# A change to a kernel

A Trainium2 kernel in Tile for eight cores. Each change is traced through the code before it is run; then its result is given, and at the end why.

## The inputs

From the reference program:

~~~python
D_MODEL = 2048
BATCH = 1
SEQ = 256
DEPTH = 1
D_CONV = D_MODEL // 2
CONV_WIDTH = 3
N_HEADS = 16
N_KV_HEADS = 4
HEAD_DIM = 64
D_ATTN = N_HEADS * HEAD_DIM
D_KV = N_KV_HEADS * HEAD_DIM
WINDOW = 128
BLOCK = 128
ROPE_THETA = 10000.0
N_BRANCH = 2
D_FF = 5632
EPS = 1e-6
SPLIT_SIZES = (D_CONV, D_CONV, D_CONV, D_ATTN, D_KV, D_KV, D_MODEL, D_MODEL)
SPLIT_POINTS = tuple(int(p) for p in np.cumsum(SPLIT_SIZES)[:-1])
D_IN_PROJ = int(sum(SPLIT_SIZES))
kernel_name = "hybrid_gated_shortconv_swa_convffn"
_drawn_inputs = setup_float32
def setup_float32(seed: int = 0) -> dict:
    key = jax.random.key(0)
    ks = jax.random.split(key, 16)
    f32 = jnp.float32
    def nrm(k, shape, fan_in):
        return jax.random.normal(k, shape, f32) * (fan_in ** -0.5)
    x = jax.random.normal(ks[0], (BATCH, SEQ, D_MODEL), f32)
    return {
        "x": x,
        "norm_mix_g": 1.0 + 0.02 * jax.random.normal(ks[1], (DEPTH, D_MODEL), f32),
        "w_in": nrm(ks[2], (DEPTH, D_MODEL, D_IN_PROJ), D_MODEL),
        "b_gate": 0.02 * jax.random.normal(ks[3], (DEPTH, N_BRANCH * D_MODEL), f32),
        "conv_a_w": nrm(ks[4], (DEPTH, CONV_WIDTH, D_CONV), CONV_WIDTH),
        "w_out_a": nrm(ks[5], (DEPTH, D_CONV, D_MODEL), D_CONV),
        "sink_logits": 0.5 * jax.random.normal(ks[6], (DEPTH, N_HEADS), f32),
        "w_o_attn": nrm(ks[7], (DEPTH, D_ATTN, D_MODEL), D_ATTN),
        "w_mix_out": nrm(ks[8], (DEPTH, D_MODEL, D_MODEL), D_MODEL),
        "norm_ffn_g": 1.0 + 0.02 * jax.random.normal(ks[9], (DEPTH, D_MODEL), f32),
        "ffn_w_up": nrm(ks[10], (DEPTH, D_MODEL, 2 * D_FF), D_MODEL),
        "ffn_conv_w": nrm(ks[11], (DEPTH, CONV_WIDTH, 2 * D_FF), CONV_WIDTH),
        "ffn_conv_b": 0.02 * jax.random.normal(ks[12], (DEPTH, 2 * D_FF), f32),
        "ffn_w_down": nrm(ks[13], (DEPTH, D_FF, D_MODEL), D_FF),
        "norm_final_g": 1.0 + 0.02 * jax.random.normal(ks[14], (D_MODEL,), f32),
    }
def setup_float32(seed=0):
    import zlib
    import numpy as np
    out = dict(_drawn_inputs(seed))
    spreads = {}
    factors = {'norm_mix_g': 2.88,
     'b_gate': 8.0,
     'sink_logits': 64.0,
     'norm_ffn_g': 12.908,
     'ffn_conv_b': 13.439,
     'norm_final_g': 7.759}
    for name, (base, spread) in spreads.items():
        noise = np.random.default_rng([zlib.crc32(name.encode()), seed]).standard_normal(out[name].shape)
        drawn = base * np.exp(spread * noise) if base else spread * noise
        out[name] = __import__('jax').numpy.asarray(drawn.astype(out[name].dtype))
    for name, factor in factors.items():
        out[name] = (out[name] * factor).astype(out[name].dtype)
    return out
def setup_inputs():
    return {k: jnp.asarray(v).astype(jnp.bfloat16) for k, v in setup_float32(0).items()}
~~~

## The kernel

This version passes the check below. Parts that the changes do not touch are left out, as marked.

~~~python
import numpy as np
import ml_dtypes
from concourse import mybir, bass
from concourse.libnrt import get_dma_mask_from_physical, logical_to_physical_core_id, PhysicalAddress
F32 = mybir.dt.float32
BF = mybir.dt.bfloat16
OP = mybir.AluOpType
AF = mybir.ActivationFunctionType
AX = mybir.AxisListType
RG = [list(range(8))]
P = 128
T = 256
EPS = 1e-6
FF = 5632
FC = 704
def input_shard_spec():
    c = ("core_a", "core_b", "hbm")
    return {
        "w_out_a": (None, None, c),
        "w_o_attn": (None, None, c),
        "w_mix_out": (None, None, c),
        "ffn_w_down": (None, None, c),
        "norm_ffn_g": (None, c),
        "norm_final_g": (c,),
        "conv_a_w": (None, None, c),
        "sink_logits": (None, c),
    }
def _consts():
    ident = np.eye(P, dtype=np.float32)
# ... lines 30 to 44 left out
def kernel(tc, ins, outs):
    nc = tc.nc
    PE, DVE, ACT, POOL, SP = nc.tensor, nc.vector, nc.scalar, nc.gpsimd, nc.sync
    out = outs[0][0]
    x = ins["x"][0].rearrange("(h p) d -> p h d", p=P)
    win = ins["w_in"][0].rearrange("(k p) n -> p k n", p=P)
# ... lines 51 to 58 left out
    def sync_dep(a, b):
        tc.add_manual_dep(
            a.ins, b.ins.name,
            mybir.DependencyInfo(mybir.DependencyClass.Sync, mybir.DependencyReason.DATA),
            reason="pace",
        )
# ... lines 65 to 71 left out
    ):
        z_1 = rp.tile([P, 2, T], BF, name="z_1")
        z_2 = rp.tile([P, 2, T], BF, name="z_2")
        kv = rp.tile([P, T], BF, name="kv")
        r_conv = rp.tile([P, 8, T], BF, name="r_conv")
        r_att = rp.tile([P, 8, T], BF, name="r_att")
        r_m = [rp.tile([P, 8, T], BF, name=f"r_m{j}") for j in range(2)]
        r_h = [rp.tile([P, 8, T], BF, name=f"r_h{j}") for j in range(2)]
        r_ss = rp.tile([P, 8, 2], F32, name="r_ss")
        r_act = [rp.tile([P, 8, T], BF, name=f"r_act{i}") for i in range(5)]
        r_a5 = rp.tile([64, 8, T], BF, name="r_a5")
        r_f = [rp.tile([P, 8, T], BF, name=f"r_f{i}") for i in range(2)]
        r_fs = [rp.tile([P, 8, 1], F32, name=f"r_fs{i}") for i in range(2)]
# ... lines 85 to 88 left out
        ):
            sem_i = iter(cc.sems)
            def bcast(dst, src):
                s = next(sem_i)
                inc = cc.remote_dma_broadcast_einops(dst[:], src, remote_sem=s, repeat="R p f -> S p R f")
                cc.wait_inc(s, inc, acquire=[dst[:]])
            def pair_swap(dst_of, src_own, src_peer):
                s = next(sem_i)
                for arm in tc.SwitchCoreId([mybir.EngineType.Pool], n=256):
                    r = arm.logical % 8
                    me = arm.pa.phys
                    other = logical_to_physical_core_id(arm.logical - r + (r ^ 1), arm.node_id_4, trn_type="TRN2")
                    mask = get_dma_mask_from_physical(me, other)
                    tr = []
                    for who, half, src in ((other, 0x00ff, src_peer(r % 2)), (me, 0xff00, src_own(r % 2))):
                        pa_ = PhysicalAddress.from_phys(who)
                        tr.append(bass.RemoteDMATransfer(
                            dma_engine_mask=mask & half, src=src,
                            dsts=[bass.Dst(dst_of(r % 2), rid=pa_.rid, pnc=pa_.pnc, write_sem=s.sem)],
                        ))
                    cc.remote_dma_fused(tr)
                return s
            xt = sp.tile([P, 2, 2048], BF, name="xt", tag="xt")
            ident = sp.tile([P, P], BF, name="ident")
            prow_g = sp.tile([16, P], BF, name="prow_g")
            prow = sp.tile([9, P], BF, name="prow")
            dum = sp.tile([P, 512], BF, name="dum", tag="hhi")
            DVE.memset(dum[:], 0.0)
            def warm(n):
                ps = pm.tile([P, 512], F32, name="warm_ps", tag="m")
                for _ in range(n):
                    PE.matmul(ps[:], dum[:, 0:P], dum[:], start=True, stop=True)
            warm(6)
            def xload(c):
                ACT.dma_start(out=xt[:, :, 512 * c:512 * c + 512], in_=x[:, :, 512 * c:512 * c + 512])
            xload(0)
            ACT.dma_start(out=ident[:], in_=ident_d[:])
            for c in range(1, 4):
                xload(c)
            POOL.dma_start(out=prow_g[:], in_=ins["norm_mix_g"][0].rearrange("(k p) -> k p", p=P))
            mhalf = sp.tile([P, 2], F32, name="mhalf")
            POOL.memset(mhalf[:], -0.5)
            cvp = sp.tile([P, T + 2], F32, name="cvp")
            POOL.memset(cvp[:], 0.0)
            spid = SP.partition_id()
            w_1 = wp.tile([P, 16, T], BF, name="w_1", tag="w_1")
            off1 = (spid // 2) * 256 + (spid % 2) * 2048 + 1024
            wdmas = []
            for c in range(4):
                wdmas.append(SP.dma_start(out=w_1[:, 4 * c:4 * c + 4], in_=win[:, 4 * c:4 * c + 4, bass.ds(off1, 256)]))
            def wload(dst, src, after=None):
                d = SP.dma_start(out=dst, in_=src)
                sync_dep(d, wdmas[-2])
                if after is not None:
                    sync_dep(d, after)
                wdmas.append(d)
                return d
            w_kv = wp.tile([P, 16, 64], BF, name="w_kv", tag="w_kv")
            wload(w_kv[:], win[:, :, bass.ds((spid // 2) * 64 + (spid % 2) * 256 + 4096, 64)])
            w_2 = wp.tile([P, 16, T], BF, name="w_2", tag="w_2")
            off2 = (spid // 2) * 256 - (spid % 2) * 2048 + 2048
            cst = sp.tile([P, 1152], BF, name="cst")
            for c in range(2):
                wload(w_2[:, 8 * c:8 * c + 8], win[:, 8 * c:8 * c + 8, bass.ds(off2, 256)])
                if c == 0:
                    SP.dma_start(out=cst[:], in_=const_d[:])
            snk = sp.tile([P, 2], BF, name="snk")
            SP.dma_start(out=snk[:], in_=ins["sink_logits"][0].partition_broadcast(P))
            SP.dma_start(out=prow[0:2, :], in_=ins["norm_ffn_g"][0].rearrange("(k p) -> k p", p=P))
            SP.dma_start(out=prow[6:9, :], in_=ins["conv_a_w"][0])
            for a in range(2):
                SP.dma_start(
                    out=prow[2 + 2 * a:4 + 2 * a, :],
                    in_=ins["b_gate"][0, bass.ds(spid * 256 + 2048 * a, 256)].rearrange("(k p) -> k p", p=P),
                )
            rot = cst[:, 0:128]
# ... lines 165 to 167 left out
            xo = sp.tile([P, 2, T], BF, name="xo", tag="xo")
            w_g = [wp.tile([P, 16, T], BF, name=f"w_g{a}", tag=f"w_g{a}") for a in range(2)]
            def gload(a, kh, after=None):
                wload(w_g[a][:, 8 * kh:8 * kh + 8], win[:, 8 * kh:8 * kh + 8, bass.ds(spid * 256 + 4608 + 2048 * a, 256)], after)
            w_oa = wp.tile([P, 8, T], BF, name="w_oa", tag="w_oa")
            w_ob = wp.tile([P, 8, T], BF, name="w_ob", tag="w_ob")
            w_mx = wp.tile([P, 16, T], BF, name="w_mx")
            w_u = wp.tile([P, 2, 16, FC], BF, name="w_u")
            gfb = sp.tile([P, T], BF, name="gfb")
            def uload(a, kh, lo, hi, after=None):
                wload(
                    w_u[:, a, 8 * kh:8 * kh + 8, lo:hi],
                    wup[:, 8 * kh:8 * kh + 8, bass.ds(spid * FC + FF * a + lo, hi - lo)], after,
                )
            ss = sp.tile([P, 2, 4], F32, name="ss")
            xT = sp.tile([P, 16, T], BF, name="xT", tag="xT")
            prm = sp.tile([P, 25], F32, name="prm")
            prmg_ps = pm.tile([P, 16], BF, name="prmg_ps", tag="m")
            acc1 = [pa.tile([P, 512], F32, name="acc", tag="acc")[:, 0:T] for _ in range(2)]
            for c in range(4):
                tps = pm.tile([P, 4, T], BF, name="tps", tag="m")
# ... lines 189 to 198 left out
                for h in range(2):
                    junk = tp.tile([P, 512], BF, name="junk", tag="t")
                    ACT.activation(out=junk[:], in_=xt[:, h, 512 * c:512 * c + 512], func=AF.Square, accum_out=ss[:, h, c:c + 1])
                if c > 0:
                    for j in range(2):
                        for k in range(4 * c - 4, 4 * c):
                            PE.matmul(acc1[j], w_1[:, k, j * P:(j + 1) * P], xT[:, k, :], start=(k == 0), stop=False)
            for j in range(2):
                for k in range(12, 16):
                    PE.matmul(acc1[j], w_1[:, k, j * P:(j + 1) * P], xT[:, k, :], start=False, stop=(k == 15))
            s_1 = sp.tile([P, 2, T], BF, name="s_1", tag="hlo")
            for j in range(2):
                cp1 = ACT.copy(out=s_1[:, j, :], in_=acc1[j])
            gload(0, 0, cp1)
            sem_1 = pair_swap(lambda p_: z_1[:, p_], lambda p_: s_1[:, p_], lambda p_: s_1[:, 1 - p_])
            def rstd_from(ss_ap, nm):
                s2 = sp.tile([P, 2], F32, name=nm + "_s")
                DVE.tensor_reduce(out=s2[:], in_=ss_ap, axis=AX.X, op=OP.add)
                s3 = sp.tile([P, 2], F32, name=nm + "_t")
                DVE.tensor_scalar(out=s3[:], in0=s2[:], scalar1=1.0 / 2048, scalar2=EPS, op0=OP.mult, op1=OP.add)
                r = sp.tile([P, 2], F32, name=nm)
                POOL.tensor_tensor(out=r[:], in0=s3[:], in1=mhalf[:], op=OP.pow)
                return r
            identf = sp.tile([P, P], F32, name="identf")
            DVE.tensor_copy(out=identf[:], in_=ident[:])
            def bc_rows(r, nm):
                ps = pm.tile([P, T], F32, name=nm + "_ps", tag="m")
                for h in range(2):
                    PE.matmul(ps[:, h * P:(h + 1) * P], r[:, h:h + 1].to_broadcast([P, P]), identf[:], start=True, stop=True)
                return ps
            rstd = rstd_from(ss[:], "rstd1")
            def proj(w, lo=0, m=P):
                ps = pa.tile([P, 512], F32, name="acc", tag="acc")[:, 0:T]
                for k in range(16):
                    PE.matmul(ps[0:m, :], w[:, k, lo:lo + m], xT[:, k, :], start=(k == 0), stop=(k == 15))
                return ps
            kv_ps = proj(w_kv, 0, 64)
            s_kv = sp.tile([64, T], BF, name="s_kv")
            cpk = ACT.copy(out=s_kv[:], in_=kv_ps[0:64])
            gload(0, 1, cpk)
            wload(w_oa[:], woa)
            sem_kv = pair_swap(lambda p_: kv[64 * p_:64 * p_ + 64], lambda p_: s_kv[:], lambda p_: s_kv[:])
            acc2 = [pa.tile([P, 512], F32, name="acc", tag="acc")[:, 0:T] for _ in range(2)]
            def unit2(j, klo, khi):
                for k in range(klo, khi):
                    PE.matmul(acc2[j], w_2[:, k, j * P:(j + 1) * P], xT[:, k, :], start=(k == 0), stop=(k == 15))
            s_2 = sp.tile([P, 2, T], BF, name="s_2")
            unit2(0, 0, 16)
            rb_ps = bc_rows(rstd, "rb")
            rb = sp.tile([P, T], F32, name="rb", tag="rb")
            DVE.tensor_copy(out=rb[:], in_=rb_ps[:])
            cosr = sp.tile([P, T], F32, name="cosr", tag="cosr")
            sinr = sp.tile([P, T], F32, name="sinr", tag="sinr")
            DVE.tensor_tensor(out=cosr[:], in0=cosT, in1=rb[:], op=OP.mult)
            DVE.tensor_tensor(out=sinr[:], in0=sinT, in1=rb[:], op=OP.mult)
            rb2 = sp.tile([P, T], F32, name="rb2", tag="rb2")
            ACT.activation(out=rb2[:], in_=rb_ps[:], func=AF.Square)
            ACT.copy(out=s_2[:, 0, :], in_=acc2[0])
            cc.wait_inc(sem_1, 16, acquire=[z_1[:]])
            c_z = z_1[:, 0]
            q_z = z_1[:, 1]
            rq_ps = pm.tile([P, T], F32, name="rq_ps", tag="m")
            PE.matmul(rq_ps[:], rot, q_z, start=True, stop=True)
            q1 = tp.tile([P, T], F32, name="q1", tag="t")
            DVE.tensor_tensor(out=q1[:], in0=q_z, in1=cosr[:], op=OP.mult)
            q2 = tp.tile([P, T], F32, name="q2", tag="t")
            DVE.tensor_tensor(out=q2[:], in0=rq_ps[:], in1=sinr[:], op=OP.mult)
            qr = sp.tile([P, T], BF, name="qr")
            DVE.tensor_tensor(out=qr[:], in0=q1[:], in1=q2[:], op=OP.add)
            cs = tp.tile([P, T], F32, name="cs", tag="t")
# ... lines 269 to 271 left out
            rk_ps = pm.tile([64, T], F32, name="rk_ps", tag="m")
            PE.matmul(rk_ps[:], rot[0:64, 0:64], kv[0:64, :], start=True, stop=True)
            vt_ps = pm.tile([P, 2, P], BF, name="vt_ps", tag="m")
# ... lines 275 to 277 left out
            k1 = tp.tile([64, T], F32, name="k1", tag="t")
            DVE.tensor_tensor(out=k1[:], in0=kv[0:64, :], in1=cosr[0:64, :], op=OP.mult)
            k2 = tp.tile([64, T], F32, name="k2", tag="t")
            DVE.tensor_tensor(out=k2[:], in0=rk_ps[:], in1=sinr[0:64, :], op=OP.mult)
            kr = sp.tile([P, T], BF, name="kr")
# ... lines 283 to 289 left out
            V = sp.tile([P, 2, 64], BF, name="V")
# ... lines 291 to 293 left out
            def gate_mm(a, j):
                return proj(w_g[a], j * P)
            th = [[None, None], [None, None]]
            def gate_act(a, j, ps):
                gt = tp.tile([P, T], F32, name="gt", tag="t")
                DVE.tensor_tensor(out=gt[:], in0=ps[:], in1=rb[:], op=OP.mult)
                t = sp.tile([P, T], F32, name=f"th{a}{j}", tag=("rb2", "cosr", "sinr", "th3")[2 * a + j])
                ACT.activation(out=t[:], in_=gt[:], func=AF.Tanh, bias=gb5[:, 2 * a + j:2 * a + j + 1], scale=0.5)
                th[a][j] = t
            sinkf = sp.tile([P, 2], F32, name="sinkf")
            DVE.tensor_copy(out=sinkf[:], in_=snk[:])
            prm_ps = pm.tile([P, 9], BF, name="prm_ps", tag="m")
            PE.transpose(prm_ps[:], prow[:], ident[0:9, 0:9])
            DVE.tensor_copy(out=prm[:, 16:25], in_=prm_ps[:])
            gb5 = sp.tile([P, 4], F32, name="gb5")
            DVE.tensor_scalar(out=gb5[:], in0=prm[:, 18:22], scalar1=0.5, scalar2=None, op0=OP.mult)
            pr = sp.tile([P, 2, 2, T], BF, name="pr", tag="pr")
            prn = sp.tile([P, 2, 2, T], BF, name="prn", tag="prn")
            ptb = sp.tile([P, 2, 2, T], BF, name="ptb", tag="ptb")
            mx = sp.tile([P, 2, 2], F32, name="mx")
            mm_ = sp.tile([P, 2, 2], F32, name="mm_")
            nm = sp.tile([P, 2, 2], F32, name="nm")
            rs = sp.tile([P, 2, 2], F32, name="rs")
            es = sp.tile([P, 2, 2], F32, name="es")
            den = sp.tile([P, 2, 2], F32, name="den")
            rd = sp.tile([P, 2, 2], F32, name="rd")
            s_ps = []
            for h in range(2):
                s = pm.tile([P, 2, T], F32, name="s_ps", tag="m")
                for b in range(2):
                    PE.matmul(s[:, b, :], ident[:], mask[:, b * T:(b + 1) * T], start=True, stop=False)
                    PE.matmul(s[:, b, :], qr[64 * h:64 * h + 64, b * P:(b + 1) * P], kr[64 * h:64 * h + 64, :], start=False, stop=True)
                s_ps.append(s)
            for h in range(2):
                DVE.tensor_reduce(out=mx[:, h, :], in_=s_ps[h][:], axis=AX.X, op=OP.max)
                DVE.tensor_scalar(out=mm_[:, h, :], in0=mx[:, h, :], scalar1=0.125, scalar2=sinkf[:, h:h + 1], op0=OP.mult, op1=OP.max)
                DVE.tensor_scalar(out=nm[:, h, :], in0=mm_[:, h, :], scalar1=-1.0, scalar2=None, op0=OP.mult)
                for b in range(2):
                    ACT.activation(out=pr[:, h, b, :], in_=s_ps[h][:, b, :], func=AF.Exp, bias=nm[:, h, b:b + 1], scale=0.125, accum_out=rs[:, h, b:b + 1])
                ACT.activation(out=es[:, h, :], in_=nm[:, h, :], func=AF.Exp, bias=sinkf[:, h:h + 1])
            g00 = gate_mm(0, 0)
            g01 = gate_mm(0, 1)
            cc.wait_inc(sem_2, 16, acquire=[z_2[:]])
            DVE.tensor_tensor(out=cvp[:, 1:T + 1], in0=z_2[:, 0], in1=cs[:], op=OP.mult)
            ct = [tp.tile([P, T], F32, name=f"ct{i}", tag="t") for i in range(3)]
            DVE.tensor_scalar(out=ct[0][:], in0=cvp[:, 1:T + 1], scalar1=prm[:, 23:24], scalar2=None, op0=OP.mult)
            def norm_p(h):
                DVE.tensor_tensor(out=den[:, h, :], in0=rs[:, h, :], in1=es[:, h, :], op=OP.add)
                DVE.reciprocal(out=rd[:, h, :], in_=den[:, h, :])
                for b in range(2):
                    DVE.tensor_scalar(out=prn[:, h, b, :], in0=pr[:, h, b, :], scalar1=rd[:, h, b:b + 1], scalar2=None, op0=OP.mult)
# ... lines 345 to 348 left out
            ctr = tp.tile([P, T], F32, name="ctr", tag="t")
            DVE.tensor_tensor(out=ctr[:], in0=ct[2][:], in1=rb[:], op=OP.mult)
            s_conv = sp.tile([P, T], BF, name="s_conv")
# ... lines 352 to 354 left out
            for h in range(2):
                pt_ps = pm.tile([P, 2, T], BF, name="pt_ps", tag="m")
# ... lines 357 to 363 left out
            o_ps = pm.tile([P, T], F32, name="o_ps", tag="m")
# ... lines 365 to 367 left out
            s_att = sp.tile([P, T], BF, name="s_att")
            sa_i = ACT.copy(out=s_att[:], in_=o_ps[:])
            wload(w_mx[:, 8:16], wmx[:, 8:16], sa_i)
            uload(0, 0, 0, 256)
            uload(0, 1, 0, 256)
            bcast(r_att, s_att[:])
            gate_act(1, 0, g10)
            g11 = gate_mm(1, 1)
            ppid = POOL.partition_id()
            prow2 = sp.tile([44, P], BF, name="prow2")
            fw = ins["ffn_conv_w"][0]
            fb = ins["ffn_conv_b"][0]
            for v in range(4):
                src = fw[v] if v < 3 else fb
                for a in range(2):
                    POOL.dma_start(
                        out=prow2[v * 11 + 5 * a:v * 11 + 5 * a + 5, :],
                        in_=src[bass.ds(ppid * FC + FF * a, 640)].rearrange("(k p) -> k p", p=P),
                    )
                    POOL.dma_start(
                        out=prow2[v * 11 + 10:v * 11 + 11, 64 * a:64 * a + 64],
                        in_=src[bass.ds(ppid * FC + FF * a + 640, 64)].unsqueeze(0),
                    )
            xo_ps = pm.tile([P, 2, T], BF, name="xo_ps", tag="m")
            for j in range(2):
                for h in range(2):
                    PE.transpose(xo_ps[:, j, h * P:(h + 1) * P], xo[:, h, j * P:(j + 1) * P], ident[:])
            xT_o = sp.tile([P, 2, T], F32, name="xT_o", tag="pr")
            xg_o = sp.tile([P, 2, T], F32, name="xg_o", tag="prn")
            ACT.copy(out=xT_o[:], in_=xo_ps[:])
            for j in range(2):
                ACT.mul(out=xg_o[:, j, :], in_=xo_ps[:, j, :], mul=prm[:, 16 + j:17 + j])
            g2h = sp.tile([P, 2], F32, name="g2h")
            DVE.tensor_scalar(out=g2h[:], in0=prm[:, 16:18], scalar1=0.5, scalar2=None, op0=OP.mult)
            gate_act(1, 1, g11)
            ident2 = sp.tile([P, 2, T], BF, name="ident2")
            POOL.memset(ident2[:], 0.0)
            for j in range(2):
                POOL.tensor_scalar(out=ident2[:, j, j * P:(j + 1) * P], in0=ident[:], scalar1=2.0, scalar2=None, op0=OP.mult)
            def kacc(ps, w, rv, lo, first, last, ks):
                for n, (kw, kr_) in enumerate(ks):
                    PE.matmul(ps[:], w[:, kw, lo:lo + P], rv[:, kr_, :], start=(first and n == 0), stop=(last and n == len(ks) - 1))
            k8 = [(k, k) for k in range(8)]
            yas = []
            for j in range(2):
                ya = pa.tile([P, 512], F32, name="acc", tag="acc")[:, 0:T]
# ... lines 414 to 416 left out
            for j in range(2):
                ma = tp.tile([P, T], F32, name="ma", tag="t")
                DVE.scalar_tensor_tensor(out=ma[:], in0=th[0][j][:], scalar=1.0, in1=yas[j], op0=OP.add, op1=OP.mult)
                mas.append(ma)
            for j in range(2):
                ma = mas[j]
                yb = pa.tile([P, 512], F32, name="acc", tag="acc")[:, 0:T]
                kacc(yb, w_ob, r_att, j * P, True, True, k8)
                mb = tp.tile([P, T], F32, name="mb", tag="t")
                DVE.scalar_tensor_tensor(out=mb[:], in0=th[1][j][:], scalar=1.0, in1=yb[:], op0=OP.add, op1=OP.mult)
                s_m = sp.tile([P, T], BF, name=f"s_m{j}")
# ... lines 428 to 433 left out
            mxp = [pa.tile([P, 512], F32, name="acc", tag="acc")[:, 0:T] for _ in range(2)]
            for j in range(2):
                kacc(mxp[j], w_mx, r_m[0], j * P, True, False, kp[0])
            hh = sp.tile([P, 2, T], F32, name="hh", tag="ptb")
            for j in range(2):
                kacc(mxp[j], w_mx, r_m[1], j * P, False, True, kp[1])
                s_h = sp.tile([P, T], BF, name=f"s_h{j}")
# ... lines 441 to 443 left out
            hsq = sp.tile([P, 2, T], BF, name="hsq", tag="xo")
            ACT.activation(out=hsq[:], in_=hh[:], func=AF.Square)
            hhi = sp.tile([P, 2, T], BF, name="hhi", tag="hhi")
            hlo = sp.tile([P, 2, T], BF, name="hlo", tag="hlo")
            DVE.tensor_copy(out=hhi[:], in_=hh[:])
            DVE.tensor_tensor(out=hlo[:], in0=hh[:], in1=hhi[:], op=OP.subtract)
            ones = sp.tile([P, 1], BF, name="ones")
            POOL.memset(ones[:], 1.0)
            def up_w(i, a):
                return w_u[:, a, :, P * i:P * i + P] if i < 5 else w_c[:, :, :]
            def up_part(ps, i, a, j):
                w = up_w(i, a)
                for s in range(8):
                    PE.matmul(ps[:], w[:, 2 * s + j, :], r_h[j][:, s, :], start=(j == 0 and s == 0), stop=(j == 1 and s == 7))
            rb3 = sp.tile([P, T], F32, name="rb3", tag="rb")
            Ubuf = sp.tile([P, 4, T + 2], F32, name="Ubuf", tag="xt")
            POOL.memset(Ubuf[:], 0.0)
            un = [0]
            def scale_in(ps):
                U = Ubuf[:, un[0] % 4]
                un[0] += 1
                DVE.tensor_tensor(out=U[:, 1:T + 1], in0=ps[:], in1=rb3[:], op=OP.mult)
                return U
            def tap1(U, row):
                c1 = tp.tile([P, T], F32, name="c1", tag="t")
                ACT.activation(out=c1[:], in_=U[:, 1:T + 1], func=AF.Identity, bias=prm2[:, 33 + row:34 + row], scale=prm2[:, 11 + row:12 + row])
                return c1
            def tap0(U, c1, row):
                c2 = tp.tile([P, T], F32, name="c2", tag="t")
                DVE.scalar_tensor_tensor(out=c2[:], in0=U[:, 0:T], scalar=prm2[:, row:row + 1], in1=c1[:], op0=OP.mult, op1=OP.add)
                return c2
            def tap2(U, c2, row, lo=0, hi=P, dst=None):
                if dst is None:
                    dst = tp.tile([P, T], F32, name="c3", tag="t")[:]
                DVE.scalar_tensor_tensor(out=dst, in0=U[lo:hi, 2:T + 2], scalar=prm2[lo:hi, 22 + row:23 + row], in1=c2[lo:hi, :], op0=OP.mult, op1=OP.add)
                return dst
            def tanh_half(ca, m):
                tt = tp.tile([P, T], F32, name="tt", tag="t")
                ACT.activation(out=tt[0:m], in_=ca, func=AF.Tanh, scale=0.5)
                return tt
            def glu(tt, ca, cg, dst, m):
                sg = tp.tile([P, T], F32, name="sg", tag="t")
                DVE.scalar_tensor_tensor(out=sg[0:m], in0=tt[0:m], scalar=1.0, in1=ca, op0=OP.add, op1=OP.mult)
                DVE.tensor_tensor(out=dst, in0=sg[0:m], in1=cg, op=OP.mult)
            def a_out(i, ps):
                U = scale_in(ps)
                ca = tap2(U, tap0(U, tap1(U, i), i), i)
                tt = tanh_half(ca, P)
                sg = sp.tile([P, T], F32, name=f"sg{i}", tag=("rb2", "cosr", "sinr", "th3")[i % 4])
                DVE.scalar_tensor_tensor(out=sg[:], in0=tt[:], scalar=1.0, in1=ca, op0=OP.add, op1=OP.mult)
                return sg
            def g_out(i, sg, ps):
                U = scale_in(ps)
                cg = tap2(U, tap0(U, tap1(U, 5 + i), 5 + i), 5 + i)
                s_a = sp.tile([P, T], BF, name=f"s_a{i}", tag=f"s_a{i % 3}")
                DVE.tensor_tensor(out=s_a[:], in0=sg[:], in1=cg, op=OP.mult)
                bcast(r_act[i], s_a[:])
            ups = [pa.tile([P, 512], F32, name="acc", tag="acc")[:, 0:T] for _ in range(4)]
            order4 = ((0, 0), (1, 0), (0, 1), (1, 1))
            for n, (i, a) in enumerate(order4):
                up_part(ups[n], i, a, 0)
                if n == 0:
                    s2_ps = pm.tile([P, 2], F32, name="s2_ps", tag="m")
# ... lines 507 to 509 left out
                    s_ss = sp.tile([P, 2], F32, name="s_ss")
                    ss_i = ACT.copy(out=s_ss[:], in_=s2_ps[:])
                    uload(0, 0, 256, 704, ss_i)
                    uload(0, 1, 256, 704)
                    uload(1, 0, 256, 704)
                    uload(1, 1, 256, 704)
                    bcast(r_ss, s_ss[:])
            prm2_ps = pm.tile([P, 44], BF, name="prm2_ps", tag="m")
            PE.transpose(prm2_ps[:], prow2[:], ident[0:44, 0:44])
            prm2 = sp.tile([P, 44], F32, name="prm2")
            ACT.copy(out=prm2[:], in_=prm2_ps[:])
            rstd2 = rstd_from(r_ss[:].rearrange("p r t -> p t r"), "rstd2")
            sgs = {}
            for n, (i, a) in enumerate(order4):
                up_part(ups[n], i, a, 1)
                if n == 0:
                    rb3_ps = bc_rows(rstd2, "rb3")
                    ACT.copy(out=rb3[:], in_=rb3_ps[:])
                if a == 0:
                    sgs[i] = a_out(i, ups[n])
                else:
                    g_out(i, sgs[i], ups[n])
            w_c = wp.tile([P, 16, P], BF, name="w_c", tag="w_g1")
            dps = [pa.tile([P, 512], F32, name="dps", tag="acc")[:, 0:T] for _ in range(2)]
            for h in range(2):
                for j in range(2):
                    PE.matmul(dps[h][:], hhi[:, j, h * P:(h + 1) * P], ident2[:, j, :], start=(j == 0), stop=False)
                    PE.matmul(dps[h][:], hlo[:, j, h * P:(h + 1) * P], ident2[:, j, :], start=False, stop=False)
            wd = [wp.tile([P, 2, 8, T], BF, name=f"wd{i}", tag=("w_1", "w_2", "w_g0")[i]) for i in range(3)]
            w_d = [wd[i // 2][:, i % 2] for i in range(5)]
# ... lines 540 to 545 left out
            def up_tile(i, a):
                ps = pa.tile([P, 512], F32, name="acc", tag="acc")[:, 0:T]
                for j in range(2):
                    up_part(ps, i, a, j)
                return ps
            for i in range(2, 5):
                sgs[i] = a_out(i, up_tile(i, 0))
            for a in range(2):
                POOL.tensor_copy(out=w_c[:, :, 64 * a:64 * a + 64], in_=w_u[:, a, :, 640:704])
            g_out(2, sgs[2], up_tile(2, 1))
            ps = up_tile(5, 0)
            U5 = scale_in(ps)
            c25 = tap0(U5, tap1(U5, 10), 10)
            ca5 = tap2(U5, c25, 10, 0, 64, tp.tile([64, T], F32, name="ca5", tag="t")[:])
            tt5 = tanh_half(ca5, 64)
            cg5 = tap2(U5, c25, 10, 64, 128, tp.tile([64, T], F32, name="cg5", tag="t")[:])
            s_a5 = sp.tile([64, T], BF, name="s_a5")
            glu(tt5, ca5, cg5, s_a5[:], 64)
            bcast(r_a5, s_a5[:])
            a5 = sp.tile([P, 4, T], BF, name="a5", tag="xT")
            r5v = r_a5[:].rearrange("p (b a) n -> p a b n", a=2)
            POOL.tensor_copy(out=a5[0:64], in_=r5v[:, 0])
            POOL.tensor_copy(out=a5[64:128], in_=r5v[:, 1])
            for i in range(3, 5):
                g_out(i, sgs[i], up_tile(i, 1))
            def down(h, i):
                for s in range(4 if i == 5 else 8):
                    if i == 5:
                        l, r = a5[:, s, h * P:(h + 1) * P], w_d5[:, s, :]
                    else:
                        l, r = r_act[i][:, s, h * P:(h + 1) * P], w_d[i][:, s, :]
                    PE.matmul(dps[h][:], l, r, start=False, stop=(i == 4 and s == 7))
            for h, i in ((0, 0), (0, 1), (1, 0), (1, 1), (0, 2), (0, 5), (0, 3)):
                down(h, i)
            for h in range(2):
                for i in ((4,) if h == 0 else (2, 5, 3, 4)):
                    down(h, i)
                s_f = sp.tile([P, T], BF, name=f"s_f{h}")
                DVE.scalar_tensor_tensor(out=s_f[:], in0=dps[h][:], scalar=0.5, in1=gfb[:], op0=OP.mult, op1=OP.mult)
                fj = tp.tile([P, T], BF, name="fj", tag="t")
                s_fs = sp.tile([P, 1], F32, name=f"s_fs{h}")
# ... lines 587 to 589 left out
                f1 = sp.tile([P, 1], F32, name=f"f1{h}")
                DVE.tensor_reduce(out=f1[:], in_=r_fs[h][:].rearrange("p r t -> p t r"), axis=AX.X, op=OP.add)
                f2 = sp.tile([P, 1], F32, name=f"f2{h}")
                DVE.tensor_scalar(out=f2[:], in0=f1[:], scalar1=1.0 / 2048, scalar2=EPS, op0=OP.mult, op1=OP.add)
                f3 = sp.tile([P, 1], F32, name=f"f3{h}")
                POOL.tensor_tensor(out=f3[:], in0=f2[:], in1=mhalf[:, 0:1], op=OP.pow)
                o = wp.tile([P, 2048], BF, name=f"o{h}", tag=("w_oa", "w_ob")[h])
# ... lines 597 to 602 left out
~~~

## The check

Each version is built for the chip and then run in the instruction-level simulator with its race detector on. The run must end, and the outputs must be finite and agree with the reference within bounds. A version can fail by a data race, a semaphore race, a deadlock, NaN or inf, wrong values, a read of memory that it has not written, or a refusal by the build. The simulator fills memory that was never written with NaN and refuses most reads of bytes that still belong to an earlier tile. Tile gives a tile its slot at its first write; tiles of one tag take their slots in the order in which the code first writes them, while other ready work may be reordered; a deadlock over slots is found when the kernel is built.

## Change 1, to the kernel above

~~~diff
--- before.py
+++ after.py
@@ -119,23 +119,22 @@
                 for _ in range(n):
                     PE.matmul(ps[:], dum[:, 0:P], dum[:], start=True, stop=True)
             warm(6)
-            def xload(c):
-                ACT.dma_start(out=xt[:, :, 512 * c:512 * c + 512], in_=x[:, :, 512 * c:512 * c + 512])
-            xload(0)
+            ACT.dma_start(out=xt[:, :, 0:512], in_=x[:, :, 0:512])
             ACT.dma_start(out=ident[:], in_=ident_d[:])
-            for c in range(1, 4):
-                xload(c)
-            POOL.dma_start(out=prow_g[:], in_=ins["norm_mix_g"][0].rearrange("(k p) -> k p", p=P))
+            ACT.dma_start(out=xt[:, :, 512:1024], in_=x[:, :, 512:1024])
             mhalf = sp.tile([P, 2], F32, name="mhalf")
             POOL.memset(mhalf[:], -0.5)
             cvp = sp.tile([P, T + 2], F32, name="cvp")
             POOL.memset(cvp[:], 0.0)
+            SP.dma_start(out=prow_g[:], in_=ins["norm_mix_g"][0].rearrange("(k p) -> k p", p=P))
             spid = SP.partition_id()
             w_1 = wp.tile([P, 16, T], BF, name="w_1", tag="w_1")
             off1 = (spid // 2) * 256 + (spid % 2) * 2048 + 1024
             wdmas = []
-            for c in range(4):
-                wdmas.append(SP.dma_start(out=w_1[:, 4 * c:4 * c + 4], in_=win[:, 4 * c:4 * c + 4, bass.ds(off1, 256)]))
+            for lo, hi in ((0, 4), (4, 8), (8, 16)):
+                if lo == 8:
+                    SP.dma_start(out=xt[:, :, 1024:2048], in_=x[:, :, 1024:2048])
+                wdmas.append(SP.dma_start(out=w_1[:, lo:hi], in_=win[:, lo:hi, bass.ds(off1, 256)]))
             def wload(dst, src, after=None):
                 d = SP.dma_start(out=dst, in_=src)
                 sync_dep(d, wdmas[-2])
@@ -156,11 +155,30 @@
             SP.dma_start(out=snk[:], in_=ins["sink_logits"][0].partition_broadcast(P))
             SP.dma_start(out=prow[0:2, :], in_=ins["norm_ffn_g"][0].rearrange("(k p) -> k p", p=P))
             SP.dma_start(out=prow[6:9, :], in_=ins["conv_a_w"][0])
+            SP.dma_start(
+                out=prow[2:6, :].rearrange("(a k) p -> a k p", a=2),
+                in_=ins["b_gate"][0].rearrange("(a n) -> a n", a=2)[:, bass.ds(spid * 256, 256)].rearrange("a (k p) -> a k p", p=P),
+            )
+            prow2 = sp.tile([44, P], BF, name="prow2")
+            fw = ins["ffn_conv_w"][0].rearrange("v (a n) -> a v n", a=2)
+            fb = ins["ffn_conv_b"][0].rearrange("(a n) -> a n", a=2)
             for a in range(2):
                 SP.dma_start(
-                    out=prow[2 + 2 * a:4 + 2 * a, :],
-                    in_=ins["b_gate"][0, bass.ds(spid * 256 + 2048 * a, 256)].rearrange("(k p) -> k p", p=P),
+                    out=prow2[15 * a:15 * a + 15, :].rearrange("(v k) p -> v k p", v=3),
+                    in_=fw[a, :, bass.ds(spid * FC, 640)].rearrange("v (k p) -> v k p", p=P),
                 )
+            SP.dma_start(
+                out=prow2[30:40, :].rearrange("(a k) p -> a k p", a=2),
+                in_=fb[:, bass.ds(spid * FC, 640)].rearrange("a (k p) -> a k p", p=P),
+            )
+            SP.dma_start(
+                out=prow2[40:43, :].rearrange("v (a c) -> v a c", a=2),
+                in_=fw.rearrange("a v n -> v a n")[:, :, bass.ds(spid * FC + 640, 64)],
+            )
+            SP.dma_start(
+                out=prow2[43:44, :].rearrange("v (a c) -> v a c", a=2),
+                in_=fb[:, bass.ds(spid * FC + 640, 64)].unsqueeze(0),
+            )
             rot = cst[:, 0:128]
             mask = cst[:, 128:640]
             cosT = cst[:, 640:896]
@@ -210,7 +228,6 @@
             for j in range(2):
                 cp1 = ACT.copy(out=s_1[:, j, :], in_=acc1[j])
             gload(0, 0, cp1)
-            sem_1 = pair_swap(lambda p_: z_1[:, p_], lambda p_: s_1[:, p_], lambda p_: s_1[:, 1 - p_])
             def rstd_from(ss_ap, nm):
                 s2 = sp.tile([P, 2], F32, name=nm + "_s")
                 DVE.tensor_reduce(out=s2[:], in_=ss_ap, axis=AX.X, op=OP.add)
@@ -219,32 +236,27 @@
                 r = sp.tile([P, 2], F32, name=nm)
                 POOL.tensor_tensor(out=r[:], in0=s3[:], in1=mhalf[:], op=OP.pow)
                 return r
-            identf = sp.tile([P, P], F32, name="identf")
-            DVE.tensor_copy(out=identf[:], in_=ident[:])
             def bc_rows(r, nm):
                 ps = pm.tile([P, T], F32, name=nm + "_ps", tag="m")
                 for h in range(2):
                     PE.matmul(ps[:, h * P:(h + 1) * P], r[:, h:h + 1].to_broadcast([P, P]), identf[:], start=True, stop=True)
                 return ps
+            identf = sp.tile([P, P], F32, name="identf")
+            DVE.tensor_copy(out=identf[:], in_=ident[:])
             rstd = rstd_from(ss[:], "rstd1")
+            sem_1 = pair_swap(lambda p_: z_1[:, p_], lambda p_: s_1[:, p_], lambda p_: s_1[:, 1 - p_])
             def proj(w, lo=0, m=P):
                 ps = pa.tile([P, 512], F32, name="acc", tag="acc")[:, 0:T]
                 for k in range(16):
                     PE.matmul(ps[0:m, :], w[:, k, lo:lo + m], xT[:, k, :], start=(k == 0), stop=(k == 15))
                 return ps
             kv_ps = proj(w_kv, 0, 64)
+            rb_ps = bc_rows(rstd, "rb")
             s_kv = sp.tile([64, T], BF, name="s_kv")
             cpk = ACT.copy(out=s_kv[:], in_=kv_ps[0:64])
             gload(0, 1, cpk)
             wload(w_oa[:], woa)
             sem_kv = pair_swap(lambda p_: kv[64 * p_:64 * p_ + 64], lambda p_: s_kv[:], lambda p_: s_kv[:])
-            acc2 = [pa.tile([P, 512], F32, name="acc", tag="acc")[:, 0:T] for _ in range(2)]
-            def unit2(j, klo, khi):
-                for k in range(klo, khi):
-                    PE.matmul(acc2[j], w_2[:, k, j * P:(j + 1) * P], xT[:, k, :], start=(k == 0), stop=(k == 15))
-            s_2 = sp.tile([P, 2, T], BF, name="s_2")
-            unit2(0, 0, 16)
-            rb_ps = bc_rows(rstd, "rb")
             rb = sp.tile([P, T], F32, name="rb", tag="rb")
             DVE.tensor_copy(out=rb[:], in_=rb_ps[:])
             cosr = sp.tile([P, T], F32, name="cosr", tag="cosr")
@@ -253,6 +265,12 @@
             DVE.tensor_tensor(out=sinr[:], in0=sinT, in1=rb[:], op=OP.mult)
             rb2 = sp.tile([P, T], F32, name="rb2", tag="rb2")
             ACT.activation(out=rb2[:], in_=rb_ps[:], func=AF.Square)
+            acc2 = [pa.tile([P, 512], F32, name="acc", tag="acc")[:, 0:T] for _ in range(2)]
+            def unit2(j, klo, khi):
+                for k in range(klo, khi):
+                    PE.matmul(acc2[j], w_2[:, k, j * P:(j + 1) * P], xT[:, k, :], start=(k == 0), stop=(k == 15))
+            s_2 = sp.tile([P, 2, T], BF, name="s_2")
+            unit2(0, 0, 16)
             ACT.copy(out=s_2[:, 0, :], in_=acc2[0])
             cc.wait_inc(sem_1, 16, acquire=[z_1[:]])
             c_z = z_1[:, 0]
@@ -302,11 +320,6 @@
                 th[a][j] = t
             sinkf = sp.tile([P, 2], F32, name="sinkf")
             DVE.tensor_copy(out=sinkf[:], in_=snk[:])
-            prm_ps = pm.tile([P, 9], BF, name="prm_ps", tag="m")
-            PE.transpose(prm_ps[:], prow[:], ident[0:9, 0:9])
-            DVE.tensor_copy(out=prm[:, 16:25], in_=prm_ps[:])
-            gb5 = sp.tile([P, 4], F32, name="gb5")
-            DVE.tensor_scalar(out=gb5[:], in0=prm[:, 18:22], scalar1=0.5, scalar2=None, op0=OP.mult)
             pr = sp.tile([P, 2, 2, T], BF, name="pr", tag="pr")
             prn = sp.tile([P, 2, 2, T], BF, name="prn", tag="prn")
             ptb = sp.tile([P, 2, 2, T], BF, name="ptb", tag="ptb")
@@ -331,6 +344,11 @@
                 for b in range(2):
                     ACT.activation(out=pr[:, h, b, :], in_=s_ps[h][:, b, :], func=AF.Exp, bias=nm[:, h, b:b + 1], scale=0.125, accum_out=rs[:, h, b:b + 1])
                 ACT.activation(out=es[:, h, :], in_=nm[:, h, :], func=AF.Exp, bias=sinkf[:, h:h + 1])
+            prm_ps = pm.tile([P, 9], BF, name="prm_ps", tag="m")
+            PE.transpose(prm_ps[:], prow[:], ident[0:9, 0:9])
+            DVE.tensor_copy(out=prm[:, 16:25], in_=prm_ps[:])
+            gb5 = sp.tile([P, 4], F32, name="gb5")
+            DVE.tensor_scalar(out=gb5[:], in0=prm[:, 18:22], scalar1=0.5, scalar2=None, op0=OP.mult)
             g00 = gate_mm(0, 0)
             g01 = gate_mm(0, 1)
             cc.wait_inc(sem_2, 16, acquire=[z_2[:]])
@@ -373,21 +391,6 @@
             bcast(r_att, s_att[:])
             gate_act(1, 0, g10)
             g11 = gate_mm(1, 1)
-            ppid = POOL.partition_id()
-            prow2 = sp.tile([44, P], BF, name="prow2")
-            fw = ins["ffn_conv_w"][0]
-            fb = ins["ffn_conv_b"][0]
-            for v in range(4):
-                src = fw[v] if v < 3 else fb
-                for a in range(2):
-                    POOL.dma_start(
-                        out=prow2[v * 11 + 5 * a:v * 11 + 5 * a + 5, :],
-                        in_=src[bass.ds(ppid * FC + FF * a, 640)].rearrange("(k p) -> k p", p=P),
-                    )
-                    POOL.dma_start(
-                        out=prow2[v * 11 + 10:v * 11 + 11, 64 * a:64 * a + 64],
-                        in_=src[bass.ds(ppid * FC + FF * a + 640, 64)].unsqueeze(0),
-                    )
             xo_ps = pm.tile([P, 2, T], BF, name="xo_ps", tag="m")
             for j in range(2):
                 for h in range(2):
@@ -459,45 +462,69 @@
             Ubuf = sp.tile([P, 4, T + 2], F32, name="Ubuf", tag="xt")
             POOL.memset(Ubuf[:], 0.0)
             un = [0]
-            def scale_in(ps):
+            def s1(i, a, ps):
+                if i < 5:
+                    t0, tb = 15 * a + i, 30 + 5 * a + i
+                    rows = (t0, t0 + 5, t0 + 10, tb)
+                else:
+                    rows = (40, 41, 42, 43)
                 U = Ubuf[:, un[0] % 4]
                 un[0] += 1
                 DVE.tensor_tensor(out=U[:, 1:T + 1], in0=ps[:], in1=rb3[:], op=OP.mult)
-                return U
-            def tap1(U, row):
                 c1 = tp.tile([P, T], F32, name="c1", tag="t")
-                ACT.activation(out=c1[:], in_=U[:, 1:T + 1], func=AF.Identity, bias=prm2[:, 33 + row:34 + row], scale=prm2[:, 11 + row:12 + row])
-                return c1
-            def tap0(U, c1, row):
+                ACT.activation(out=c1[:], in_=U[:, 1:T + 1], func=AF.Identity, bias=prm2[:, rows[3]:rows[3] + 1], scale=prm2[:, rows[1]:rows[1] + 1])
+                return U, c1, rows
+            def tap0(st):
+                U, c1, rows = st
                 c2 = tp.tile([P, T], F32, name="c2", tag="t")
-                DVE.scalar_tensor_tensor(out=c2[:], in0=U[:, 0:T], scalar=prm2[:, row:row + 1], in1=c1[:], op0=OP.mult, op1=OP.add)
+                DVE.scalar_tensor_tensor(out=c2[:], in0=U[:, 0:T], scalar=prm2[:, rows[0]:rows[0] + 1], in1=c1[:], op0=OP.mult, op1=OP.add)
                 return c2
-            def tap2(U, c2, row, lo=0, hi=P, dst=None):
+            def tap2(st, c2, lo=0, hi=P, dst=None):
+                U, c1, rows = st
                 if dst is None:
                     dst = tp.tile([P, T], F32, name="c3", tag="t")[:]
-                DVE.scalar_tensor_tensor(out=dst, in0=U[lo:hi, 2:T + 2], scalar=prm2[lo:hi, 22 + row:23 + row], in1=c2[lo:hi, :], op0=OP.mult, op1=OP.add)
+                DVE.scalar_tensor_tensor(out=dst, in0=U[lo:hi, 2:T + 2], scalar=prm2[lo:hi, rows[2]:rows[2] + 1], in1=c2[lo:hi, :], op0=OP.mult, op1=OP.add)
                 return dst
             def tanh_half(ca, m):
                 tt = tp.tile([P, T], F32, name="tt", tag="t")
                 ACT.activation(out=tt[0:m], in_=ca, func=AF.Tanh, scale=0.5)
                 return tt
-            def glu(tt, ca, cg, dst, m):
-                sg = tp.tile([P, T], F32, name="sg", tag="t")
-                DVE.scalar_tensor_tensor(out=sg[0:m], in0=tt[0:m], scalar=1.0, in1=ca, op0=OP.add, op1=OP.mult)
-                DVE.tensor_tensor(out=dst, in0=sg[0:m], in1=cg, op=OP.mult)
-            def a_out(i, ps):
-                U = scale_in(ps)
-                ca = tap2(U, tap0(U, tap1(U, i), i), i)
-                tt = tanh_half(ca, P)
+            sgs = {}
+            pend = []
+            def s2(i, a, st):
+                c2 = tap0(st)
+                if i == 5:
+                    ca = tap2(st, c2, 0, 64, tp.tile([64, T], F32, name="ca5", tag="t")[:])
+                    cg = tap2(st, c2, 64, 128, tp.tile([64, T], F32, name="cg5", tag="t")[:])
+                    tt = tanh_half(ca, 64)
+                    sg = tp.tile([64, T], F32, name="sg5", tag="t")
+                    DVE.scalar_tensor_tensor(out=sg[:], in0=tt[0:64], scalar=1.0, in1=ca, op0=OP.add, op1=OP.mult)
+                    s_a5 = sp.tile([64, T], BF, name="s_a5")
+                    DVE.tensor_tensor(out=s_a5[:], in0=sg[:], in1=cg, op=OP.mult)
+                    bcast(r_a5, s_a5[:])
+                elif a == 0:
+                    ca = tap2(st, c2)
+                    sgs[i] = (tanh_half(ca, P), ca)
+                else:
+                    cg = tap2(st, c2)
+                    if isinstance(sgs[i], tuple):
+                        s3(i)
+                    s_a = sp.tile([P, T], BF, name=f"s_a{i}", tag=f"s_a{i % 3}")
+                    DVE.tensor_tensor(out=s_a[:], in0=sgs[i][:], in1=cg, op=OP.mult)
+                    bcast(r_act[i], s_a[:])
+            def s3(i):
+                tt, ca = sgs[i]
                 sg = sp.tile([P, T], F32, name=f"sg{i}", tag=("rb2", "cosr", "sinr", "th3")[i % 4])
                 DVE.scalar_tensor_tensor(out=sg[:], in0=tt[:], scalar=1.0, in1=ca, op0=OP.add, op1=OP.mult)
-                return sg
-            def g_out(i, sg, ps):
-                U = scale_in(ps)
-                cg = tap2(U, tap0(U, tap1(U, 5 + i), 5 + i), 5 + i)
-                s_a = sp.tile([P, T], BF, name=f"s_a{i}", tag=f"s_a{i % 3}")
-                DVE.tensor_tensor(out=s_a[:], in0=sg[:], in1=cg, op=OP.mult)
-                bcast(r_act[i], s_a[:])
+                sgs[i] = sg
+            def step(i=None, a=None, ps=None):
+                nxt = [] if i is None else [(i, a, s1(i, a, ps))]
+                for i_ in list(sgs):
+                    if isinstance(sgs[i_], tuple):
+                        s3(i_)
+                for p_ in pend:
+                    s2(*p_)
+                pend[:] = nxt
             ups = [pa.tile([P, 512], F32, name="acc", tag="acc")[:, 0:T] for _ in range(4)]
             order4 = ((0, 0), (1, 0), (0, 1), (1, 1))
             for n, (i, a) in enumerate(order4):
@@ -519,16 +546,12 @@
             prm2 = sp.tile([P, 44], F32, name="prm2")
             ACT.copy(out=prm2[:], in_=prm2_ps[:])
             rstd2 = rstd_from(r_ss[:].rearrange("p r t -> p t r"), "rstd2")
-            sgs = {}
             for n, (i, a) in enumerate(order4):
                 up_part(ups[n], i, a, 1)
                 if n == 0:
                     rb3_ps = bc_rows(rstd2, "rb3")
                     ACT.copy(out=rb3[:], in_=rb3_ps[:])
-                if a == 0:
-                    sgs[i] = a_out(i, ups[n])
-                else:
-                    g_out(i, sgs[i], ups[n])
+                step(i, a, ups[n])
             w_c = wp.tile([P, 16, P], BF, name="w_c", tag="w_g1")
             dps = [pa.tile([P, 512], F32, name="dps", tag="acc")[:, 0:T] for _ in range(2)]
             for h in range(2):
@@ -549,25 +572,18 @@
                     up_part(ps, i, a, j)
                 return ps
             for i in range(2, 5):
-                sgs[i] = a_out(i, up_tile(i, 0))
+                step(i, 0, up_tile(i, 0))
             for a in range(2):
                 POOL.tensor_copy(out=w_c[:, :, 64 * a:64 * a + 64], in_=w_u[:, a, :, 640:704])
-            g_out(2, sgs[2], up_tile(2, 1))
-            ps = up_tile(5, 0)
-            U5 = scale_in(ps)
-            c25 = tap0(U5, tap1(U5, 10), 10)
-            ca5 = tap2(U5, c25, 10, 0, 64, tp.tile([64, T], F32, name="ca5", tag="t")[:])
-            tt5 = tanh_half(ca5, 64)
-            cg5 = tap2(U5, c25, 10, 64, 128, tp.tile([64, T], F32, name="cg5", tag="t")[:])
-            s_a5 = sp.tile([64, T], BF, name="s_a5")
-            glu(tt5, ca5, cg5, s_a5[:], 64)
-            bcast(r_a5, s_a5[:])
+            step(2, 1, up_tile(2, 1))
+            step(5, 0, up_tile(5, 0))
+            step(3, 1, up_tile(3, 1))
+            step(4, 1, up_tile(4, 1))
+            step()
             a5 = sp.tile([P, 4, T], BF, name="a5", tag="xT")
             r5v = r_a5[:].rearrange("p (b a) n -> p a b n", a=2)
             POOL.tensor_copy(out=a5[0:64], in_=r5v[:, 0])
             POOL.tensor_copy(out=a5[64:128], in_=r5v[:, 1])
-            for i in range(3, 5):
-                g_out(i, sgs[i], up_tile(i, 1))
             def down(h, i):
                 for s in range(4 if i == 5 else 8):
                     if i == 5:
~~~

### Trace

1. Hunks in order.
 - `xt` arrives as 0:512 and 512:1024 on ACT and 1024:2048 on SP. `prow_g` moves from POOL to SP, and `w_1` loads as (0,4), (4,8), (8,16).
 - `prow` 2:6 is one DMA. `prow2` moves to SP with a new row order, in five DMAs.
 - `sem_1 = pair_swap` moves after `rstd`. `bc_rows` runs before `s_kv`, and `unit2(0, 0, 16)` after `rb2`.
 - `prm_ps`, `prm[:, 16:25]` and `gb5` move after the score softmax (PSUM tag "m").
 - The POOL loads of `prow2` go.
 - `scale_in/tap1/a_out/g_out` become `s1/s2/s3/step`, touching tags "t", "rb2", "cosr", "sinr", "th3", `s_a*` and `Ubuf`.
 - The up-tile loop calls `step`; the `a5` copies come after all `step` calls.

2. Head loads. The three `xt` pieces cover 0..2047 once, and chunk c reads 512c..512c+511, so chunks 2 and 3 depend on the SP load. The `w_1` pieces cover k = 0..15. `wdmas` starts with 3 entries, so `sync_dep(d, wdmas[-2])` finds index 1 on the first `wload`. `prow_g` keeps its single full write. No byte loses its writer.

3. `prow`. The source is `b_gate` as (2, 2048), columns spid*256..+255, as a k p. Destination row 2+2a+k equals the old row, so `prm[:, 18:22]` keeps its meaning.

4. Values in `prow2`. `fw` has shape (2, 3, 5632); `fw[a, :, ds(spid*704, 640)]` gives row 15a+5v+k. Bias row is 30+5a+k. Tail taps are rows 40..42 with a in column halves, and tail bias is row 43. `s1` uses `t0 = 15a+i`, `t0+5`, `t0+10`, `tb = 30+5a+i`. For (0,0): 0, 5, 10, 30. For (2,1): 17, 22, 27, 37. For (4,1): 19, 24, 29, 39. For i = 5: 40, 41, 42, 43. `rows[0]` feeds U from 0, `rows[1]` the centre, `rows[2]` U from 2, `rows[3]` the bias: taps 0, 1, 2 as before. Rows 0..43 are all named by a destination, and the largest source column is 7*704+703 = 5631.

5. Are the destination patterns addressable? `prow2[0:15].rearrange("(v k) p -> v k p", v=3)` has dim 0 stepping 5 partitions and dim 1 stepping 1; `prow[2:6]` and `prow2[30:40]` have the same form. The Trainium skill, "DMA: Bandwidth & Descriptors", warns that an SBUF-side DMA pattern whose non-leading dim steps whole partitions builds and runs but mis-addresses, because the partition comes from dim 0 only. Here step 5 with count 3 over step 1 with count 5 is exactly 15 consecutive partitions, so the two dims fold into one, leaving a plain 15-row pattern; the page's example `p k f` cannot fold. The printed lines do not show whether the builder folds it. Unfolded, rows 1..4 would never be written and the transpose of `prow2` would read them. This stays an open risk. Rows 40:43 and 43:44 split only the free dimension, which is legal.

6. Early reorder. `identf` is written before `bc_rows` is called. On POOL, `pow` precedes `pair_swap`; `rstd` needs `ss` and `mhalf`, neither dependent on the swap. `next(sem_i)` still serves `sem_1` and then `sem_kv`. `rb_ps` is read by the DVE copy and the ACT Square, and neither waits for `unit2`, so its "m" slot returns. `cosr` and `rb` still precede their readers.

7. `prm_ps` after `s_ps`. Could it starve? Both `s_ps` tiles are released by `mx` and Exp, which need `snk` and not `prm`. `prm[:, 23:24]` is first read at `ct[0]`, after the new place. `gb5` is a closure name read when `gate_act` runs; its calls come later still. Closed.

8. `step` by hand.
 - (0,0): s1 only. (1,0): s1, s2(0,0) leaves a tuple. (0,1): s3(0), s2(1,0). (1,1): s3(1), s2(0,1), broadcast 0.
 - (2,0): s2(1,1), broadcast 1. (3,0): s2(2,0). (4,0): s3(2), s2(3,0). (2,1): s3(3), s2(4,0).
 - (5,0): s3(4), s2(2,1), broadcast 2. (3,1): s2(5,0), broadcast a5. (4,1): s2(3,1). `step()`: s2(4,1).

 Broadcast order is 0, 1, 2, 5, 3, 4 as before, so each semaphore keeps its buffer.

9. Rings. `Ubuf` slot n%4 is rewritten at step n+4, while its last read is at step n+1; n runs 0..10, and columns 0 and 257 keep the memset zeros. `sg4` takes tag "rb2" from `sg0`, whose reader s2(0,1) came at (1,1). `s_a3` takes `s_a0`'s tag after broadcast 0. Names `s2` and `s3` inside `rstd_from` are locals and do not hide the functions.

10. Tag "t". A middle trip: c1 of n+1 is written while c1 of n, c3 and tt live, 4 tiles; s3 then frees two without needing c1 of n+1. The tightest trip is s2(5,0) inside `step(3,1)`: c1(3,1) is already written, then c2, ca5, cg5 (4 live), tt after c2 is freed (4), and sg5 makes c1(3,1), ca5, cg5, tt, sg5 = 5. c1(3,1) is freed only by a tap0 whose c2 follows sg5 in tag order. With 4 slots this is a deadlock; with 5 it closes. The old code needed 4 (c2, ca5, tt5, cg5). The count for `tp` is in the left-out lines 65 to 71, so this is possible, not shown.

11. i = 5 operands. `ca5`, `cg5` and `sg5` sit on partitions 0..63; `tap2` with 64, 128 reads U, c2 and `prm2` all from partition 64, so its inputs share a quadrant. The final product reads `sg` and `cg`, both from partition 0.

12. Tail. The `a5` copies follow the `r_a5` broadcast with its acquire, and tag "xT" is free after the gate projections. Each up-tile bank is released by the multiply in `s1` at once, so PE does not wait on the deferred `s2`.

13. Weighing. Values, order, rings and semaphores agree. Two places are undecided: the folded-partition DMA destinations (step 5), the riskiest new access, closed only by 15, 10 and 4 consecutive rows being one dimension; and the fifth "t" slot (step 10). Neither fails on the printed lines. The forecast is a pass, with a mis-addressed or refused `prow2` load and a slot deadlock as the alternatives.

Verdict before the run: it passes the check (chance of passing: 64 in 100).

### Result

The version read memory that it had not written, or went out of bounds.

~~~text
concourse.bass_interp.WorkerFailure: Worker process crashed during simulation: 1 (exit code 1), 2 (exit code 1), 3 (exit code 1), 4 (exit code 1), 5 (exit code 1), 6 (exit code 1), 7 (exit code 1), 8 (exit code 1)
Worker 1 raised ValueError: prow_140: access pattern [[256, 2], [1, 256]] at element offset 256, with 2-byte elements, spans bytes [0, 512) of each partition, counted from the tensor's first byte there, but the tensor's bytes there are [0, 256). On trn2 a run past the end does not wrap into the next partition: it lands on whatever is allocated after the tensor in the same one. Keep the access inside the tensor, or allocate one tensor that covers the whole range
(The other workers' errors are in this exception's `raised`, and on stderr.)
~~~

## Trying a fix

Step 5 named this risk. The message's offset 256 is row 2 of `prow[2:6, :]`; `[[256, 2], [1, 256]]` folds k into the free dimension, so each partition spans 512 bytes of its 256. Consecutive-row destinations are needed here and in `prow2[15 * a:15 * a + 15]` and `prow2[30:40]`.

~~~diff
--- before.py
+++ after.py
@@ -156,20 +156,22 @@
             SP.dma_start(out=prow[0:2, :], in_=ins["norm_ffn_g"][0].rearrange("(k p) -> k p", p=P))
             SP.dma_start(out=prow[6:9, :], in_=ins["conv_a_w"][0])
-            SP.dma_start(
-                out=prow[2:6, :].rearrange("(a k) p -> a k p", a=2),
-                in_=ins["b_gate"][0].rearrange("(a n) -> a n", a=2)[:, bass.ds(spid * 256, 256)].rearrange("a (k p) -> a k p", p=P),
-            )
+            for a in range(2):
+                SP.dma_start(
+                    out=prow[2 + 2 * a:4 + 2 * a, :],
+                    in_=ins["b_gate"][0, bass.ds(spid * 256 + 2048 * a, 256)].rearrange("(k p) -> k p", p=P),
+                )
             prow2 = sp.tile([44, P], BF, name="prow2")
             fw = ins["ffn_conv_w"][0].rearrange("v (a n) -> a v n", a=2)
             fb = ins["ffn_conv_b"][0].rearrange("(a n) -> a n", a=2)
             for a in range(2):
+                for v in range(3):
+                    SP.dma_start(
+                        out=prow2[15 * a + 5 * v:15 * a + 5 * v + 5, :],
+                        in_=fw[a, v, bass.ds(spid * FC, 640)].rearrange("(k p) -> k p", p=P),
+                    )
                 SP.dma_start(
-                    out=prow2[15 * a:15 * a + 15, :].rearrange("(v k) p -> v k p", v=3),
-                    in_=fw[a, :, bass.ds(spid * FC, 640)].rearrange("v (k p) -> v k p", p=P),
+                    out=prow2[30 + 5 * a:35 + 5 * a, :],
+                    in_=fb[a, bass.ds(spid * FC, 640)].rearrange("(k p) -> k p", p=P),
                 )
-            SP.dma_start(
-                out=prow2[30:40, :].rearrange("(a k) p -> a k p", a=2),
-                in_=fb[:, bass.ds(spid * FC, 640)].rearrange("a (k p) -> a k p", p=P),
-            )
             SP.dma_start(
                 out=prow2[40:43, :].rearrange("v (a c) -> v a c", a=2),
~~~

Every block now names consecutive rows with one step of one row, so no pattern leaves its 256 bytes, and rows 0 to 43 keep the meaning that `s1` expects. The SP queue gains seven small loads in all and no tile grows. The message came from simulation, after the build, which speaks against the feared slot deadlock on tag "t". The three-dimensional tail loads and the deferred `s2` order have not been seen to run, so some risk stays. Chance of passing: 85 in 100.

The patched version passed the check.

The run confirms that loads with single-row steps replace the faulty form in `prow` and `prow2`, and that tag "t" does not deadlock; it was not run on a chip. The patch cures the fault and gives up part of the load merging. "gains seven small loads in all" is wrong: against the failing version four loads become ten, so six are gained. No hunk was tested alone, and the message names only `prow`; that the two `prow2` forms fail as well follows from the rule, not from a run.

## Why change 1 failed

The rule is on the Trainium skill's page "DMA: Bandwidth & Descriptors": the partition comes from dim 0 only. Before the change, each load's rows were dim 0 alone. The load would go wrong on silicon too: by the page (measured on trn2 for such patterns), `k` = 1 of partitions 2 and 4 lands after `prow`, and `PE.transpose(prm_ps[:], prow[:], ident[0:9, 0:9])` reads the unwritten rows 3 and 5.

The trace in hindsight. Step 5 found the place and the right page, then talked past it: "the two dims fold into one, leaving a plain 15-row pattern". Nothing printed performs that fold, and the rule makes no exception for consecutive partitions. Writing out the `prow` pattern, [256, 2], [128, 2], [1, 128], against a 128-element row would have shown the overrun.

Steps 3 and 4 counted rows on the flat view, so "Destination row 2+2a+k equals the old row" and "Rows 0..43 are all named by a destination" do not hold for the addressing. Step 5's aside is also short: without folding, only rows 0, 5, 10, 15, 20, 25, 30 and 35 of the first forty rows of `prow2` start a run, so far more than rows 1..4 go unwritten. Step 13's "Neither fails on the printed lines" is false as well: the printed `prow` line fails by the rule that step 5 cited, so its "Values" do not agree either.

Step 10's fifth "t" tile is a correct count, but the patched version keeps `s1`, `s2` and `step` as the change wrote them, and it built and ran, so no slot deadlock arose.

To carry over. When a change merges several row loads into one DMA, write out the SBUF side as [step, count] pairs: any dim after the first that steps one or more whole rows runs past the partition's row, even if the rows are consecutive; the page exempts only a destination walked through a DGE shape register.
